# A change to a kernel

A Trainium2 kernel in Tile. Each change is traced through the code before it is run; then its result is given, and at the end why.

## The inputs

From the reference program:

~~~python
D_MODEL = 1024
BATCH = 1
SEQ = 1024
DEPTH = 1
N_META = 16
BLOCK = 128
PAD_FRONT = BLOCK - N_META
WINDOW = 128
A_HEADS = 4
A_QK_DIM = 64
A_V_DIM = 2 * A_QK_DIM
A_WIDTH = A_HEADS * A_V_DIM
B_HEADS = 8
B_KV_HEADS = 2
B_GROUP = B_HEADS // B_KV_HEADS
B_HEAD_DIM = 64
B_WIDTH = B_HEADS * B_HEAD_DIM
B_KV_WIDTH = B_KV_HEADS * B_HEAD_DIM
N_BUCKETS = 32
MAX_DISTANCE = 128
N_BIAS_HEADS = A_HEADS + B_HEADS
EPS = 1e-6
NEG = -1e30
COLS = [A_HEADS * 2 * A_QK_DIM, A_HEADS * 2 * A_QK_DIM, A_WIDTH, A_WIDTH,
        B_WIDTH, B_KV_WIDTH, B_KV_WIDTH, B_WIDTH, D_MODEL, D_MODEL]
SPLITS = [int(v) for v in np.cumsum(COLS)[:-1]]
D_IN = int(sum(COLS))
kernel_name = "hybrid_diffattn_swa_gated_encoder"
_drawn_inputs = setup_inputs
def setup_inputs(seed: int = 0) -> dict:
    key = jax.random.key(seed)
    ks = jax.random.split(key, 20)
    f32 = jnp.float32
    nrm = lambda k, shape, s: jax.random.normal(k, shape, f32) * s
    return {
        "x": nrm(ks[0], (BATCH, SEQ, D_MODEL), 1.0),
        "meta_tokens": nrm(ks[1], (N_META, D_MODEL), 1.0),
        "rel_bias": nrm(ks[2], (N_BUCKETS, N_BIAS_HEADS), 0.5),
        "pre_norm_g": 1.0 + nrm(ks[3], (DEPTH, D_MODEL), 0.01),
        "w_in": nrm(ks[4], (DEPTH, D_MODEL, D_IN), D_MODEL ** -0.5),
        "b_in": nrm(ks[5], (DEPTH, D_IN), 0.01),
        "lambda_q1": nrm(ks[6], (DEPTH, A_QK_DIM), 0.1),
        "lambda_k1": nrm(ks[7], (DEPTH, A_QK_DIM), 0.1),
        "lambda_q2": nrm(ks[8], (DEPTH, A_QK_DIM), 0.1),
        "lambda_k2": nrm(ks[9], (DEPTH, A_QK_DIM), 0.1),
        "subln_g": 1.0 + nrm(ks[10], (DEPTH, A_V_DIM), 0.01),
        "sink": nrm(ks[11], (DEPTH, B_HEADS), 0.5),
        "w_out_a": nrm(ks[12], (DEPTH, A_WIDTH, D_MODEL), A_WIDTH ** -0.5),
        "w_out_b": nrm(ks[13], (DEPTH, B_WIDTH, D_MODEL), B_WIDTH ** -0.5),
        "w_out": nrm(ks[14], (DEPTH, D_MODEL, D_MODEL), D_MODEL ** -0.5),
        "post_norm_g": 1.0 + nrm(ks[15], (DEPTH, D_MODEL), 0.01),
    }
def setup_inputs(seed=0):
    import zlib
    import numpy as np
    out = dict(_drawn_inputs(seed))
    spreads = {}
    factors = {'pre_norm_g': 3.955,
     'lambda_q1': 2.953,
     'lambda_k2': 8.0,
     'subln_g': 42.779,
     'sink': 64.0,
     'post_norm_g': 46.146,
     'b_in': 4.591}
    for name, (base, spread) in spreads.items():
        noise = np.random.default_rng([zlib.crc32(name.encode()), seed]).standard_normal(out[name].shape)
        drawn = base * np.exp(spread * noise) if base else spread * noise
        out[name] = __import__('jax').numpy.asarray(drawn.astype(out[name].dtype))
    for name, factor in factors.items():
        out[name] = (out[name] * factor).astype(out[name].dtype)
    return out
~~~

## The kernel

This version passes the check below.

~~~python
import math
from contextlib import ExitStack
from functools import partial
import numpy as np
import concourse.bass as bass
import concourse.tile as tile
from concourse import mybir
from concourse.masks import make_identity
F32 = mybir.dt.float32
F32R = mybir.dt.float32r
AF = mybir.ActivationFunctionType
ALU = mybir.AluOpType
AX = mybir.AxisListType
P = 128
D = 1024
KC = D // P
T = 1024
MT = 16
C = MT + T
SPLIT = MT + 512
NB = T // P
HA = 4
EPS = 1e-6
LAM_INIT = 0.2
NEG = -1e30
QA, KA, VA, ZA, QB, KB, VB, ZB, GA, GB = 0, 512, 1024, 1536, 2048, 2560, 2688, 2816, 3328, 4352
DIN = 5376
NBIN = DIN // P
LA = 2064
LB = 512
LT = LA + LB
UW = 1936
KCH = ((0, 264), (264, 264), (528, 512))
KCH4 = ((0, 264), (264, 264), (528, 256), (784, 256))
QCH = ((16, 512), (528, 512))
SCH = ((0, 348), (348, 346), (694, 346))
BIG = 3.0e38
AHEAD = 3
def _t5_bucket(rel):
    edges = (8, 12, 16, 23, 32, 46, 64, 91)
    n = abs(rel)
    if n < 8:
        b = n
    else:
        b = 7 + sum(n >= e for e in edges)
    return b + (16 if rel > 0 else 0)
def _onehot():
    m = np.zeros((33, LT), np.float32)
    for t in range(LA - 1):
        m[_t5_bucket(t - 1039), t] = 1.0
    for t in range(LB - 1):
        rel = t - 255
        if abs(rel) <= 128:
            m[_t5_bucket(rel), LA + t] = 1.0
        else:
            m[32, LA + t] = NEG
    return m
def build(tc, ins, out, dbg=None, stop=None):
    with ExitStack() as ctx:
        _body(ctx, tc, ins, out, dbg or {}, stop)
def _body(ctx, tc, A, out, dbg, stop):
    nc = tc.nc
    pe, act, dve, pool, sp = nc.tensor, nc.scalar, nc.vector, nc.gpsimd, nc.sync
    PS = bass.MemoryType.PSUM
    const = ctx.enter_context(tc.tile_pool(name="const", bufs=1))
    dram = ctx.enter_context(tc.tile_pool(name="dram", bufs=1, space=bass.MemoryType.DRAM))
    psmm = ctx.enter_context(tc.tile_pool(name="psmm", bufs=2, space=PS))
    hpool = ctx.enter_context(tc.tile_pool(name="hpool", bufs=1))
    wpool = ctx.enter_context(tc.tile_pool(name="wpool", bufs=2))
    ident = const.tile([P, P], F32, name="ident")
    make_identity(nc, ident)
    epst = const.tile([P, 1], F32, name="epst")
    pool.memset(epst, EPS)
    eps4 = const.tile([P, 1], F32, name="eps4")
    pool.memset(eps4, 4 * EPS)
    binT = const.tile([P, NBIN], F32, name="binT")
    neglam = const.tile([P, 1], F32, name="neglam")
    nsink = const.tile([P, 8], F32, name="nsink")
    gsub = const.tile([P, 1], F32, name="gsub")
    tab_d = dram.tile([12, LT], F32, name="tab_d")
    ta_d = [dram.tile([P, LA], F32, name=f"ta_d{h}") for h in range(HA)]
    tb_d = [dram.tile([2, P, LB], F32, name=f"tb_d{c}") for c in range(4)]
    ob_d = dram.tile([4, P, T], F32, name="ob_d")
    oa_d = dram.tile([4, P, T], F32, name="oa_d")
    zb_d = dram.tile([4, P, T], F32, name="zb_d")
    hn = [[hpool.tile([P, KC, SPLIT if t == 0 else T // 2], F32R, name=f"hn{p}{t}") for t in range(2)]
          for p in range(2)]
    def hslice(part, k, st, n):
        t = 0 if st < SPLIT else 1
        o = st - t * SPLIT
        return hn[part][t][:, k, o:o + n]
    def ld(o, i):
        return sp.dma_start(o, i)
    def load_w(src, kc=KC, into=None, whole=None):
        v = src.rearrange("(k p) c -> p k c", p=P)
        his, los = into or ([], [])
        if whole is not None:
            ld(whole, v)
        for k in range(0, kc, 2):
            if k % 4 == 0 and not into:
                his.append(wpool.tile([P, 4, P], F32R, tag="wh", name="wh", bufs=4))
                los.append(wpool.tile([P, 4, P], F32R, tag="wl", name="wl", bufs=4))
            o = slice(k % 4, k % 4 + 2)
            hi, lo = his[k // 4][:, o], los[k // 4][:, o]
            if whole is None:
                raw = wpool.tile([P, 2, P], F32, tag="wr", name="wr", bufs=3)
                ld(raw, v[:, k:k + 2])
            else:
                raw = whole[:, k:k + 2]
            pool.tensor_scalar(hi, raw, 1.0, 1.0, ALU.mult, ALU.mult)
            pool.tensor_tensor(lo, raw, hi, ALU.subtract)
        return his, los
    def proj(col, chunks, evac, w=None, room=lambda: psmm.tile([P, 512], F32, tag="mm", name="mm")):
        hi, lo = w or load_w(A["w_in"][0, :, col:col + P])
        for st, n in chunks:
            ps = room()
            i = 0
            for w, part in ((hi, 0), (hi, 1), (lo, 0)):
                for k in range(KC):
                    pe.matmul(ps[:, :n], lhsT=w[k // 4][:, k % 4, :], rhs=hslice(part, k, st, n),
                              start=(i == 0), stop=(i == 3 * KC - 1))
                    i += 1
                yield
            with tc.high_priority(100):
                evac(ps, st, n, binT[:, col // P:col // P + 1])
            yield
    def rstd(ss, st, n=P):
        act.activation(st[:n, 0:1], ss, AF.Sqrt, scale=4.0 / D, bias=eps4[:n])
        dve.tensor_scalar(st[:n, 3:4], ss, -4.0 / D, -4.0 * EPS, ALU.mult, ALU.add)
        dve.reciprocal(st[:n, 1:2], st[:n, 0:1])
        dve.scalar_tensor_tensor(st[:n, 4:5], st[:n, 1:2], st[:n, 3:4], st[:n, 1:2], ALU.mult, ALU.mult)
        dve.scalar_tensor_tensor(st[:n, 2:3], st[:n, 4:5], 3.0, st[:n, 1:2], ALU.add, ALU.mult)
        return st[:n, 2:3]
    def run(*gens):
        for g in gens:
            for _ in g:
                pass
    cA = ExitStack()
    sbp = cA.enter_context(tc.tile_pool(name="sbp", bufs=2, side="right", reuse_waits="tile"))
    psT = cA.enter_context(tc.tile_pool(name="psT", bufs=2, space=PS))
    psV = cA.enter_context(tc.tile_pool(name="psV", bufs=1, space=PS))
    psS = cA.enter_context(tc.tile_pool(name="psS", bufs=3, space=PS))
    def kt():
        return [sbp.tile([P, 2, C], F32R, tag="K", name="K", bufs=4) for _ in range(2)]
    def vt():
        return [sbp.tile([P, 9, P], F32R, tag="V", name="V", bufs=4) for _ in range(2)]
    def qt():
        return sbp.tile([P, 2, T], F32R, tag="Q", name="Q", bufs=2)
    KB_ = kt()
    VB_ = vt()
    xts = {}
    def load_x(b):
        xt = sbp.tile([P, D], F32, tag=("sb", "oT")[b % 5 > 2], name="xt", bufs=(3, 2)[b % 5 > 2])
        if b < 0:
            ld(xt[:MT], A["meta_tokens"])
        else:
            ld(xt, A["x"][0, b * P:(b + 1) * P, :])
        xts[b] = xt
    tc.keep_in_program_order(act.preload_act_table_set("sqrt_and_others"))
    order = [0, 1, -1, 2, 3, 4, 5, 6, 7]
    load_x(0)
    load_x(1)
    gb = sbp.tile([P, D], F32, tag="Q", name="gb", bufs=2)
    ld(gb, A["pre_norm_g"].partition_broadcast(P).rearrange("p o d -> p (o d)"))
    load_x(-1)
    bin_raw = sbp.tile([NBIN, P], F32, tag="am", name="bin_raw", bufs=1)
    pool.dma_start(bin_raw, A["b_in"].rearrange("o (c p) -> (o c) p", p=P))
    rb = const.tile([33, 12], F32, name="rb")
    rbs = const.tile([33, 2, 12], F32R, name="rbs")
    pool.memset(rb[32:33], 1.0)
    pool.dma_start(rb[:32], A["rel_bias"])
    oh = [sbp.tile([33, LT // 2], F32, tag="U", name="oh") for _ in range(2)]
    for j in range(2):
        pool.dma_start(oh[j], A["onehot"][:, j * (LT // 2):(j + 1) * (LT // 2)])
    pins = {}
    def pinned(eng, ins):
        if eng in pins:
            tc.add_manual_dep(ins.ins, pins[eng].ins.name, mybir.DependencyInfo(
                mybir.DependencyClass.NoSync, mybir.DependencyReason.DATA), reason="norm first")
    xss = {}
    def norm_block(b):
        n = MT if b < 0 else P
        xt = xts.pop(b)
        xs = sbp.tile([P, D], F32, tag=("ah", "al")[b % 2], name="xs")
        st = sbp.tile([P, 8], F32, tag="st", name="st", bufs=9)
        pins[act] = act.activation(xs[:n], xt[:n], AF.Square, accum_out=st[:n, 5:6])
        r = rstd(st[:n, 5:6], st, n)
        pins[dve] = dve.scalar_tensor_tensor(xs[:n], xt[:n], r, gb[:n], ALU.mult, ALU.mult)
        xss[b] = xs
    def turn_block(b):
        n = MT if b < 0 else P
        xs = xss.pop(b)
        t = 0 if b < 4 else 1
        o = 0 if b < 0 else (MT + b * P - t * SPLIT)
        for h in range(2):
            pt = (psT, psS)[h].tile([P, 4, P], F32, tag=("pT", "s")[h], name="pt")
            for k in range(4):
                kk = h * 4 + k
                pe.transpose(out=pt[:, k, :n], in_=xs[:n, kk * P:(kk + 1) * P], identity=ident[:n, :n])
            hi = hn[0][t][:, h * 4:h * 4 + 4, o:o + n]
            lo = hn[1][t][:, h * 4:h * 4 + 4, o:o + n]
            act.activation(hi, pt[:, :, :n], AF.Copy)
            dve.tensor_tensor(lo, pt[:, :, :n], hi, ALU.subtract)
    half = LT // 2
    hots = []
    def prepare():
        dve.tensor_copy(rbs[:, 0], rb)
        dve.tensor_tensor(rbs[:, 1], rb, rbs[:, 0], ALU.subtract)
        for j in range(2):
            hot = sbp.tile([33, half], F32R, tag="K", name="hot", bufs=4)
            pool.tensor_scalar(hot, oh[j], 1.0, 1.0, ALU.mult, ALU.mult)
            hots.append(hot)
    def tables():
        for j in range(2):
            hot = hots[j]
            tab = sbp.tile([12, half], F32, tag="U", name="tab")
            for s in range(0, half, 512):
                w = min(512, half - s)
                pb = psS.tile([P, 512], F32, tag="s", name="pb")
                for x in range(2):
                    pe.matmul(pb[:12, :w], lhsT=rbs[:, x], rhs=hot[:, s:s + w], start=(x == 0), stop=(x == 1))
                act.activation(tab[:, s:s + w], pb[:12, :w], AF.Copy, scale=8.0)
            act.dma_start(tab_d[:, j * half:(j + 1) * half], tab)
        b_copy(0)
        b_copy(1)
    def b_copy(c):
        r = tab_d[HA + 2 * c:HA + 2 * c + 2, LA:]
        act.dma_start(tb_d[c], bass.AP(r.tensor, r.offset, [[LT, 2], [0, P], [1, LB]]))
    def a_copy(h):
        r = tab_d[h, :LA]
        act.dma_start(ta_d[h], bass.AP(r.tensor, r.offset, [[0, P], [1, LA]]))
    onesm = const.tile([P, P], F32, name="onesm")
    pool.memset(onesm, 1.0 / P)
    def q_proj(col, Q, w=None):
        def evac(ps, st, n, b):
            o = st - MT
            act.activation(Q[:64, 0, o:o + n], ps[:64, :n], AF.Identity, bias=b[:64])
            act.activation(Q[64:, 1, o:o + n], ps[64:, :n], AF.Identity, bias=b[64:])
            dve.scalar_tensor_tensor(Q[64:, 0, o:o + n], ps[:64, :n], b[:64], Q[:64, 0, o:o + n],
                                     ALU.add, ALU.subtract)
            dve.scalar_tensor_tensor(Q[:64, 1, o:o + n], ps[64:, :n], b[64:], Q[64:, 1, o:o + n],
                                     ALU.add, ALU.subtract)
        yield from proj(col, QCH, evac, w)
    def k_proj(col, KH, KL, w=None):
        def evac(ps, st, n, b):
            for m in range(2):
                r = slice(64 * m, 64 * m + 64)
                hi = KH[r, m, st:st + n]
                x = act.activation(hi, ps[r, :n], AF.Identity, bias=b[r])
                y = dve.scalar_tensor_tensor(KL[r, m, st:st + n], ps[r, :n], b[r], hi, ALU.add, ALU.subtract)
                if w is not None:
                    pinned(act, x)
                    pinned(dve, y)
        yield from proj(col, KCH if w is None else KCH4, evac, w)
        for X in (KH, KL):
            Xf = X.bitcast(F32)
            act.dma_start(Xf[64:, 0], Xf[:64, 0])
            act.dma_start(Xf[:64, 1], Xf[64:, 1])
        yield
    def v_proj(col, put, w=None):
        vT = sbp.tile([P, C], F32, tag="oT", name="vT")
        def evac(ps, st, n, b):
            x = act.activation(vT[:, st:st + n], ps[:, :n], AF.Identity, bias=b)
            if w is not None:
                pinned(act, x)
        yield from proj(col, KCH if w is None else KCH4, evac, w)
        for b0, nb, rows in ((0, 4, P), (4, 4, P), (8, 1, MT)):
            pt = psT.tile([P, 4, P], F32, tag="pT", name="pT")
            for j in range(nb):
                o = 0 if b0 == 8 else MT + (b0 + j) * P
                pe.transpose(out=pt[:rows, j, :], in_=vT[:, o:o + rows], identity=ident)
            put(pt[:rows, :nb], b0, nb, rows)
            yield
    def put_a(VH, VL):
        def put(pt, b0, nb, rows):
            hi = VH[:rows, b0:b0 + nb]
            act.activation(hi, pt, AF.Copy)
            dve.tensor_tensor(VL[:rows, b0:b0 + nb], pt, hi, ALU.subtract)
        return put
    def put_b(VB):
        def put(pt, b0, nb, rows):
            for g in range(2):
                src = pt[:, :, 64 * g:64 * g + 64]
                hi = VB[g][:rows, b0:b0 + nb, :64]
                act.activation(hi, src, AF.Copy)
                dve.tensor_tensor(VB[g][:rows, b0:b0 + nb, 64:], src, hi, ALU.subtract)
        return put
    def take(gens, n):
        while n > 0 and gens:
            try:
                next(gens[0])
                n -= 1
            except StopIteration:
                gens.pop(0)
    def b_table(c):
        TB = sbp.tile([P, 2, 384], F32, tag="U", name="TB")
        ld(TB, bass.AP(tb_d[c].tensor, tb_d[c].offset + 127, [[LB - 1, P], [P * LB, 2], [1, 384]]))
        return TB
    def b_scores(c, i, Q, KH, KL, TB):
        g = c // 2
        k0, j0 = (0, 112) if i == 0 else (128 * i - 112, 0)
        W = min(384 - j0, C - k0)
        sb = sbp.tile([P, 2, 388], F32, tag="sb", name="sb", bufs=3)
        st = sbp.tile([P, 8], F32, tag="st", name="st", bufs=9)
        pool.tensor_copy(sb[:, :, 0], nsink[:, 2 * c:2 * c + 2])
        for j in range(2):
            s = psS.tile([P, 512], F32, tag="s", name="s")[:, :W]
            q = Q[:, j, i * P:(i + 1) * P]
            pe.matmul(s, lhsT=q, rhs=KH[:, g, k0:k0 + W], start=True, stop=False)
            pe.matmul(s, lhsT=q, rhs=KL[:, g, k0:k0 + W], start=False, stop=True)
            dve.tensor_tensor_reduce(out=sb[:, j, 1:W + 1], in0=s, in1=TB[:, j, j0:j0 + W], scale=-0.125,
                                     scalar=nsink[:, 2 * c + j:2 * c + j + 1], op0=ALU.add, op1=ALU.min,
                                     accum_out=st[:, j:j + 1])
            act.activation(sb[:, j, :W + 1], sb[:, j, :W + 1], AF.Exp, bias=st[:, j:j + 1], scale=-1.0,
                           accum_out=st[:, 2 + j:3 + j])
        dve.reciprocal(st[:, 4:6], st[:, 2:4])
        for j in range(2):
            pool.tensor_scalar(sb[:, j, 1:W + 1], sb[:, j, 1:W + 1], st[:, 4 + j:5 + j], 1.0, ALU.mult, ALU.mult)
        return sb
    def b_trans(i, sb):
        ah = sbp.tile([P, 4, 256], F32R, tag="ah", name="ah")
        al = sbp.tile([P, 4, 256], F32R, tag="al", name="al")
        if i == 0:
            blocks = ((17, P, 0), (17 + P, P, 1), (1, MT, 8))
        else:
            blocks = tuple((1 + P * j, P, i - 1 + j) for j in range(3 if i < NB - 1 else 2))
        for x in range(0, len(blocks), 2):
            pt = psT.tile([P, 2, 256], F32, tag="pT", name="pT")
            sub = blocks[x:x + 2]
            for y, (o, rows, _) in enumerate(sub):
                for j in range(2):
                    pe.transpose(out=pt[:rows, y, j * P:(j + 1) * P], in_=sb[:, j, o:o + rows], identity=ident)
            rows, n = sub[0][1], len(sub)
            act.activation(ah[:rows, x:x + n], pt[:rows, :n], AF.Copy)
            dve.tensor_tensor(al[:rows, x:x + n], pt[:rows, :n], ah[:rows, x:x + n], ALU.subtract)
        return ah, al, blocks
    def b_values(i, ah, al, blocks, VB, ob):
        pv = psV.tile([P, 512], F32, tag="pv", name="pv")
        n, last = 0, 2 * len(blocks) - 1
        for a in (ah, al):
            for x, (_, rows, blk) in enumerate(blocks):
                pe.matmul(pv[:, :256], lhsT=VB[:rows, blk, :], rhs=a[:rows, x, :], start=(n == 0), stop=(n == last))
                n += 1
        t = sbp.tile([P, 256], F32, tag="sq", name="bt", bufs=1)[:64]
        act.activation(t, pv[64:, :256], AF.Copy)
        for j in range(2):
            dve.tensor_tensor(ob[64 * j:64 * j + 64, i * P:(i + 1) * P], pv[:64, j * P:(j + 1) * P],
                              t[:, j * P:(j + 1) * P], ALU.add)
    def wtiles(tag):
        parts = [sbp.tile([P, KC, P], F32R, tag="V", name=tag, bufs=4) for _ in range(2)]
        return [[x[:, 4 * j:4 * j + 4] for j in range(2)] for x in parts]
    def whole():
        return sbp.tile([P, KC, P], F32, tag="K", name="wraw", bufs=4)
    W3 = [load_w(A["w_in"][0, :, KB:KB + P], whole=whole())]
    load_x(2)
    W3.append(load_w(A["w_in"][0, :, VB:VB + P], whole=whole()))
    load_x(3)
    Q = qt()
    first = []
    for j, b in enumerate(order):
        with tc.high_priority(150):
            for x in order[:AHEAD] if j == 0 else order[j + AHEAD - 1:j + AHEAD]:
                norm_block(x)
            turn_block(b)
        if j == 0:
            pb = psV.tile([P, 512], F32, tag="pv", name="pb")
            pe.transpose(out=pb[:, :NBIN], in_=bin_raw, identity=ident[:NBIN, :NBIN])
            dve.tensor_copy(binT, pb[:, :NBIN])
        if j + 5 < len(order):
            load_x(order[j + 5])
        if j == 2:
            first = [k_proj(KB, *KB_, w=W3[0]), v_proj(VB, put_b(VB_), w=W3[1])]
        if j == 6:
            lam4 = sbp.tile([P, 4, 64], F32, tag="r0", name="lam4", bufs=1)
            for m, n in enumerate(("lambda_q1", "lambda_k1", "lambda_q2", "lambda_k2")):
                ld(lam4[:, m], A[n].partition_broadcast(P).rearrange("p o d -> p (o d)"))
            ld(nsink, A["sink"].partition_broadcast(P).rearrange("p o d -> p (o d)"))
            ld(gsub, A["subln_g"].rearrange("o p -> p o"))
            dve.tensor_scalar(nsink, nsink, -1.0, None, ALU.mult)
            dve.tensor_scalar(gsub, gsub, -0.5 * (1.0 - LAM_INIT), None, ALU.mult)
            lj = sbp.tile([P, 64], F32, tag="sq", name="lj", bufs=1)
            ls = const.tile([P, 2], F32, name="ls")
            for m in range(2):
                dve.tensor_tensor(lj, lam4[:, 2 * m], lam4[:, 2 * m + 1], ALU.mult)
                dve.tensor_reduce(ls[:, m:m + 1], lj, AX.X, ALU.add)
        if j == 2:
            prepare()
        if j == 4:
            tables()
        if b == -1:
            W3.append(load_w(A["w_in"][0, :, QB:QB + P], into=wtiles("wq")))
            first.append(q_proj(QB, Q, W3[2]))
        if b == -1 or b > 1 and b % 2:
            for x, g in enumerate(first):
                if x < 2 or b in (3, 7):
                    for _ in range(4):
                        next(g)
    tc.keep_in_program_order(act.preload_act_table_set("natural_log_exp_and_others"))
    tc.keep_in_program_order(act.activation(ls, ls, AF.Exp))
    dve.tensor_tensor(neglam, ls[:, 1:2], ls[:, 0:1], ALU.subtract)
    dve.tensor_scalar(neglam, neglam, -LAM_INIT, None, ALU.add)
    TB = b_table(0)
    run(*first)
    KA_, VA_, QA_ = kt(), vt(), None
    late = []
    def flush(n=0):
        while len(late) > n:
            late.pop(0)()
    def b_step(i, sb, VB, ob, c):
        x = b_trans(i, sb)
        def values():
            b_values(i, *x, VB, ob)
            if i == NB - 1:
                act.dma_start(ob_d[c], ob)
        late.append(values)
    prev = None
    if True:
        for c in range(4):
            fill = []
            if c < 3:
                Qn = qt()
                TBn = b_table(c + 1)
                fill.append(q_proj(QB + P * (c + 1), Qn))
            else:
                QA_ = qt()
                fill.append(q_proj(QA, QA_))
            if c == 0:
                fill.append(v_proj(VA, put_a(*VA_)))
            if c == 2:
                fill.append(k_proj(KA, *KA_))
            steps = {0: 24, 1: 8, 2: 21, 3: 8}[c]
            ob = sbp.tile([P, T], F32, tag="oT", name="ob")
            if c < 2:
                b_copy(c + 2)
            else:
                a_copy(c - 2)
            for i in range(NB):
                cur = b_scores(c, i, Q, *KB_, TB)
                take(fill, (steps + NB - 1) // NB // 2)
                flush(1)
                if prev is not None:
                    prev()
                prev = partial(b_step, i, cur, VB_[c // 2], ob, c)
                take(fill, (steps + NB - 1) // NB - (steps + NB - 1) // NB // 2)
            run(*fill)
            if c < 3:
                Q, TB = Qn, TBn
    if stop == "B":
        cA.close()
        return
    def a_table(h):
        U = sbp.tile([P, UW], F32, tag="U", name="U")
        ld(U, bass.AP(ta_d[h].tensor, ta_d[h].offset + 127, [[LA - 1, P], [1, UW]]))
        return U
    def a_scores(i, Q, KH, KL, U, fill):
        st = sbp.tile([P, 8], F32, tag="st", name="st", bufs=9)
        sbs = []
        for m in range(2):
            q = Q[:, m, i * P:(i + 1) * P]
            sb = sbp.tile([P, C], F32, tag="sb", name="sb", bufs=3)
            u0 = 896 - P * i
            lim = BIG
            for o, n in SCH:
                s = psS.tile([P, 512], F32, tag="s", name="s")[:, :n]
                pe.matmul(s, lhsT=q, rhs=KH[:, m, o:o + n], start=True, stop=False)
                pe.matmul(s, lhsT=q, rhs=KL[:, m, o:o + n], start=False, stop=True)
                dve.tensor_tensor_reduce(out=sb[:, o:o + n], in0=s, in1=U[:, u0 + o:u0 + o + n], scale=-0.125,
                                         scalar=lim, op0=ALU.add, op1=ALU.min, accum_out=st[:, m:m + 1])
                lim = st[:, m:m + 1]
            act.activation(sb, sb, AF.Exp, bias=st[:, m:m + 1], scale=-1.0, accum_out=st[:, 2 + m:3 + m])
            if m == 0:
                take(fill, 1)
            sbs.append(sb)
        dve.reciprocal(st[:, 4:6], st[:, 2:4])
        dve.tensor_tensor(st[:, 6:7], st[:, 5:6], neglam, ALU.mult)
        pool.tensor_scalar(sbs[1], sbs[1], st[:, 6:7], 1.0, ALU.mult, ALU.mult)
        dve.scalar_tensor_tensor(sbs[0], sbs[0], st[:, 4:5], sbs[1], ALU.mult, ALU.add)
        return sbs[0]
    def a_trans(i, sb, box):
        if i % 2 == 0:
            box[:] = [sbp.tile([P, 4, 256], F32R, tag=t, name=t) for t in ("ah", "ah", "al", "al")]
            box.append(sbp.tile([MT, 2, 256], F32R, tag="am", name="am", bufs=1))
        h0, h1, l0, l1, am = box
        r = slice((i % 2) * P, (i % 2) * P + P)
        pt = psT.tile([P, 512], F32, tag="pT", name="pT")
        pe.transpose(out=pt[:MT, :P], in_=sb[:, :MT], identity=ident)
        act.activation(am[:, 0, r], pt[:MT, :P], AF.Copy)
        dve.tensor_tensor(am[:, 1, r], pt[:MT, :P], am[:, 0, r], ALU.subtract)
        for x, (hi, lo) in enumerate(((h0, l0), (h1, l1))):
            pt = psT.tile([P, 4, P], F32, tag="pT", name="pT")
            for j in range(4):
                o = MT + (4 * x + j) * P
                pe.transpose(out=pt[:, j], in_=sb[:, o:o + P], identity=ident)
            act.activation(hi[:, :, r], pt, AF.Copy)
            dve.tensor_tensor(lo[:, :, r], pt, hi[:, :, r], ALU.subtract)
        return box
    def a_values(i, box, VH, VL, oT):
        h0, h1, l0, l1, am = box
        pv = psV.tile([P, 512], F32, tag="pv", name="pv")
        o = pv[:, :256]
        n = 0
        for V, tiles, m in ((VH, (h0, h1), 0), (VL, (h0, h1), 0), (VH, (l0, l1), 1)):
            for blk in range(9):
                if blk < 8:
                    lhsT, rhs = V[:, blk, :], tiles[blk // 4][:, blk % 4, :]
                else:
                    lhsT, rhs = V[:MT, 8, :], am[:, m, :]
                pe.matmul(o, lhsT=lhsT, rhs=rhs, start=(n == 0), stop=(n == 26))
                n += 1
        oc = oT[:, (i - 1) * P:(i + 1) * P]
        sq = sbp.tile([P, 256], F32, tag="sq", name="sq", bufs=1)
        r0 = sbp.tile([P, 256], F32, tag="r0", name="r0", bufs=1)
        act.activation(oc, o, AF.Copy)
        act.activation(sq, o, AF.Square)
        return pv, oc, sq, r0
    def a_norm(pv, oc, sq, r0):
        ms = pv[:, 256:]
        pe.matmul(ms, lhsT=onesm, rhs=sq, start=True, stop=True)
        act.activation(r0, ms, AF.Ln, bias=epst)
        act.activation(r0, r0, AF.Exp, scale=-0.5)
        tt = sq
        dve.scalar_tensor_tensor(tt, ms, EPS, r0, ALU.add, ALU.mult)
        dve.tensor_tensor(tt, tt, r0, ALU.mult)
        dve.scalar_tensor_tensor(tt, tt, 3.0, r0, ALU.subtract, ALU.mult)
        dve.scalar_tensor_tensor(oc, oc, gsub, tt, ALU.mult, ALU.mult)
    def z_proj(j):
        z = sbp.tile([P, T], F32, tag="U", name="z")
        def evac(ps, st, n, b):
            act.activation(z[:, st - MT:st - MT + n], ps[:, :n], AF.Identity, bias=b)
        yield from proj(ZB + P * j, QCH, evac)
        act.dma_start(zb_d[j], z)
        yield
    box = []
    def a_step(h, i, sb, V, oT):
        a_trans(i, sb, box)
        if i % 2:
            b_ = list(box)
            def values():
                x = a_values(i, b_, *V, oT)
                def norm():
                    a_norm(*x)
                    if i == NB - 1:
                        act.dma_start(oa_d[h], oT)
                late.append(norm)
            late.append(values)
    U = a_table(0)
    K, V, Q = KA_, VA_, QA_
    if True:
        for h in range(HA):
            fill = []
            if h < HA - 1:
                Kn, Vn, Qn, Un = kt(), vt(), qt(), a_table(h + 1)
                if h + 2 < HA:
                    a_copy(h + 2)
                o = P * (h + 1)
                fill = [v_proj(VA + o, put_a(*Vn)), k_proj(KA + o, *Kn), q_proj(QA + o, Qn)]
            else:
                fill = [z_proj(j) for j in range(4)]
            oT = sbp.tile([P, T], F32, tag="oT", name="oT")
            for i in range(NB):
                cur = a_scores(i, Q, *K, U, fill)
                take(fill, 1)
                if late:
                    late.pop(0)()
                if prev is not None:
                    prev()
                prev = partial(a_step, h, i, cur, V, oT)
                take(fill, 3)
            if h == HA - 1:
                prev()
                flush()
            run(*fill)
            if h < HA - 1:
                K, V, Q, U = Kn, Vn, Qn, Un
    cA.close()
    if stop == "A":
        return
    SEVEN = (
        ("P1", (("p1", "P1"),)),
        ("P2", (("c11", "p1", "P2"),)),
        ("P6", (("u2", "p1", "P6"),)),
        ("P5", (("u4", "u2", "P5"),)),
        ("P3", (("c12", "u4", "P3"),)),
        ("P7", (("u3", "u2", "P7"), ("c22", "u3", "P5"))),
        ("P4", (("c21", "u3", "P4"),)))
    FIRST = (
        ("P1", (("p1", "P1"),)),
        ("P2", (("c11", "p1", "P2"),)),
        ("P3", ()),
        ("P6", (("u2", "p1", "P6"),)),
        ("P5", (("u4", "u2", "P5"), ("c12", "u4", "P3"))),
        ("P7", (("u3", "u2", "P7"), ("c22", "u3", "P5"))),
        ("P4", (("c21", "u3", "P4"),)))
    LAST = (
        ("P4", ()),
        ("P6", (("p6", "P6"),)),
        ("P5", (("u4", "p6", "P5"),)),
        ("P7", (("u3", "p6", "P7"), ("u5", "u3", "P5"), ("u6", "u3", "P4"))),
        ("P1", (("p1", "P1"), ("c22", "u5", "P1"), ("c21", "u6", "P1"), ("u7", "u4", "P1"))),
        ("P3", (("c12", "u7", "P3"),)),
        ("P2", (("c11", "p1", "P2"),)))
    H = T // 2
    mixp = ctx.enter_context(tc.tile_pool(name="mixp", bufs=1, reuse_waits="tile"))
    TB = mixp.tile([P, KC + 1, T], F32, name="TB")
    turn = [0]
    def tl():
        turn[0] += 1
        return TB[:, turn[0] % (KC + 1)]
    ga_d = dram.tile([4, P, T], F32, name="ga_d")
    gb_d = dram.tile([4, P, T], F32, name="gb_d")
    sg_d = dram.tile([KC, P, T], F32, name="sg_d")
    first = [True]
    def sigmoid(o, i, b=0.0):
        if first[0]:
            tc.keep_in_program_order(act.preload_act_table_set("sigmoid_and_others"))
        x = act.activation(o, i, AF.Sigmoid, bias=b)
        if first[0]:
            tc.keep_in_program_order(x)
            first[0] = False
    tp = ctx.enter_context(tc.tile_pool(name="tp", bufs=1, reuse_waits="tile"))
    psP = ctx.enter_context(tc.tile_pool(name="psP", bufs=6, reuse_waits="tile", space=PS))
    cG = ExitStack()
    gp = cG.enter_context(tc.tile_pool(name="gp", bufs=1, side="right", reuse_waits="tile"))
    def product():
        return psP.tile([P, H], F32, tag="pp", name="pp")
    t1, t2, t4 = [[tp.tile([P, 4, H], F32R, tag=f"t{n}{p}", name=f"t{n}{p}") for p in range(2)] for n in (1, 2, 4)]
    b11 = [hn[p][0][:, 0:4, MT:] for p in range(2)]
    b21 = [hn[p][0][:, 4:8, MT:] for p in range(2)]
    b12 = t3 = [hn[p][1][:, 0:4] for p in range(2)]
    b22 = [hn[p][1][:, 4:8] for p in range(2)]
    add, sub = ALU.add, ALU.subtract
    def split(t, x, k=slice(None), lo_eng=pool):
        act.activation(t[0][:, k], x, AF.Copy)
        lo_eng.tensor_tensor(t[1][:, k], x, t[0][:, k], sub)
    def combos():
        def halves(f):
            for j in range(2):
                k = slice(2 * j, 2 * j + 2)
                x = tl().rearrange("p (k t) -> p k t", k=2)
                f(x, k, j)
                yield
                xs[j] = x
        xs = [None, None]
        def f1(x, k, j):
            dve.tensor_tensor(x, b12[0][:, k], b11[0][:, k], sub)
            dve.tensor_tensor(x, x, b12[1][:, k], add)
            dve.tensor_tensor(x, x, b11[1][:, k], sub)
            split(t1, x, k)
        def f2(x, k, j):
            dve.tensor_tensor(x, b22[0][:, k], xs[j], sub)
            dve.tensor_tensor(x, x, b22[1][:, k], add)
            split(t2, x, k)
        def f4(x, k, j):
            dve.tensor_tensor(x, b21[0][:, k], xs[j], sub)
            dve.tensor_tensor(x, x, b21[1][:, k], add)
            split(t4, x, k)
        def f3(x, k, j):
            dve.tensor_tensor(x, b22[0][:, k], b12[0][:, k], sub)
            dve.tensor_tensor(x, x, b22[1][:, k], add)
            dve.tensor_tensor(x, x, b12[1][:, k], sub)
        for f in (f1, f2, f4, f3):
            yield from halves(f)
        for j in range(2):
            split(t3, xs[j], slice(2 * j, 2 * j + 2))
        yield
    def seven(steps, a, b, room, wroom, result, tmp=None, between={}, cut=None):
        val = dict(P1=a["a11"], P2=a["a12"], P4=a["a22"])
        def total(n, x, y, op):
            val[n] = wroom.tile([P, 4, P], F32, tag="ws", name="ws", bufs=3)
            dve.tensor_tensor(val[n], x, y, op)
        def operand(n):
            if n in ("P5", "P6", "P3") and "P5" not in val:
                total("P5", a["a21"], a["a22"], add)
            if n in ("P6", "P3") and "P6" not in val:
                total("P6", val["P5"], a["a11"], sub)
            if n == "P3":
                total(n, a["a12"], val["P6"], sub)
            if n == "P7":
                total(n, a["a11"], a["a21"], sub)
            hi = wpool.tile([P, 4, P], F32R, tag="wh", name="wh", bufs=4)
            lo = wpool.tile([P, 4, P], F32R, tag="wl", name="wl", bufs=4)
            split((hi, lo), val[n])
            return hi, lo
        x = {}
        for n, ops in steps:
            run(between.get(n, ()))
            hi, lo = operand(n)
            for cs in (slice(0, H),) if n != cut else (slice(0, H // 2), slice(H // 2, H)):
                x[n] = product()
                i = 0
                for w, part in ((hi, 0), (hi, 1), (lo, 0)):
                    for k in range(4):
                        pe.matmul(x[n][:, cs], lhsT=w[:, k], rhs=b[n][part][:, k, cs], start=(i == 0), stop=(i == 11))
                        i += 1
                for o, *src in ops:
                    if cs.start == 0:
                        x[o] = (tmp and tmp(o)) or room.tile([P, H], F32, tag="c", name="c", bufs=4 if tmp else 6)
                    src = [x[y][:, cs] for y in src]
                    if len(src) == 1:
                        act.activation(x[o][:, cs], src[0], AF.Copy)
                    else:
                        dve.tensor_tensor(x[o][:, cs], *src, add)
                    if o[0] == "c":
                        result(o, x[o][:, cs], cs)
            yield
    IN = dict(P1=b11, P2=b21, P3=b22, P4=t4, P5=t1, P6=t2, P7=t3)
    def gate_a(j, o, g):
        def evac(h, v, b):
            t = slice(h * H, h * H + H)
            sg = gp.tile([P, H], F32, tag="c", name="c", bufs=6)
            sigmoid(sg, v, b)
            dve.scalar_tensor_tensor(sg, v, b, sg, ALU.add, ALU.mult)
            dve.tensor_tensor(g[:, t], sg, o[:, t], ALU.mult)
            if h:
                act.dma_start(ga_d[j], g)
        return evac
    def gate_b(j):
        z, o, s = tl(), tl(), tl()
        ld(z, zb_d[j])
        ld(o, ob_d[j])
        sigmoid(s, z)
        dve.tensor_tensor(z, z, s, ALU.mult)
        dve.tensor_tensor(z, z, o, ALU.mult)
        act.dma_start(gb_d[j], z)
    pieces = combos()
    for j in range(4):
        o, g = tl(), tl()
        ld(o, oa_d[j])
        ev = gate_a(j, o, g)
        def evac(ps, st, n, b):
            if st == QCH[0][0]:
                next(pieces)
                next(pieces)
            ev((st - MT) // H, ps, b)
        run(proj(ZA + P * j, QCH, evac, **({"room": product} if j else {})))
    def gates(col, m, to, done=None, steps=SEVEN, between={}):
        col += P * m
        v = A["w_in"][0, :, col:col + 2 * P].rearrange("(j k p) c -> j p k c", p=P, j=2)
        a = {}
        for j in range(2):
            r = gp.tile([P, 4, 2 * P], F32, tag="wr4", name="wr4", bufs=3)
            ld(r, v[j])
            for i in range(2):
                a[f"a{i + 1}{j + 1}"] = r[:, :, i * P:i * P + P]
        count = [0, 0]
        def result(o, v, _):
            c, h = int(o[1]) - 1, int(o[2]) - 1
            sigmoid(to[c][:, h * H:h * H + H], v, binT[:, col // P + c:col // P + c + 1])
            count[c] += 1
            if done and count[c] == 2:
                done(c)
        run(seven(steps, a, IN, gp, gp, result, between=between))
    for p in range(4):
        s = [tl(), tl()]
        gates(GA, 2 * p, s, lambda c: act.dma_start(sg_d[2 * p + c], s[c]), between={} if p else {"P6": pieces})
        gate_b(p)
    for p in range(4):
        gates(GB, 2 * p, [TB[:, 2 * p + c] for c in range(2)], steps=LAST if p == 3 else SEVEN)
    cG.close()
    room = [tp.tile([P, 2, T], F32, tag=f"t4{p}", name="room") for p in range(2)]
    room = [room[j // 2][:, j % 2] for j in range(4)]
    GBs = [[t[p] for t in (t2, t1)] for p in range(2)]
    GAs = [hpool.tile([P, 4, T], F32R, tag=f"hn{p}0", name=f"ga{p}") for p in range(2)]
    GAs = [[x[:, :, h * H:h * H + H] for h in range(2)] for x in GAs]
    def gated(src, G):
        for j in range(4):
            ld(room[j], src[j])
        for h in range(2):
            for j in range(4):
                split([G[p][h] for p in range(2)], room[j][:, h * H:h * H + H], j, dve)
    def mix(br, m):
        (hi,), (lo,) = load_w(A[("w_out_b", "w_out_a")[br]][0, :, m * P:(m + 1) * P], 4)
        gh, gl = (GBs, GAs)[br]
        if br:
            ld(room[m % 4], sg_d[m])
        for h in range(2):
            t = slice(h * H, h * H + H)
            py = product()
            i = 0
            for w, g in ((hi, gh), (hi, gl), (lo, gh)):
                for k in range(4):
                    pe.matmul(py, lhsT=w[:, k, :], rhs=g[h][:, k], start=(i == 0), stop=(i == 11))
                    i += 1
            acc = TB[:, m, t]
            if br == 0:
                dve.tensor_tensor(acc, py, acc, ALU.mult)
            else:
                sg = room[m % 4][:, t]
                dve.tensor_tensor(sg, py, sg, ALU.mult)
                dve.tensor_tensor(acc, acc, sg, add)
    gated(gb_d, GBs)
    gated(ga_d, GAs)
    wsp = ctx.enter_context(tc.tile_pool(name="wsp", bufs=1, side="right", reuse_waits="tile"))
    rp = ExitStack()
    rw = rp.enter_context(tc.tile_pool(name="rw", bufs=1, side="right", reuse_waits="tile"))
    W = {}
    for j, i in ((0, 0), (0, 1), (1, 1), (1, 0)):
        W[j, i] = rw.tile([P, 4, H], F32, name=f"w{j}{i}")
        ld(W[j, i], A["w_out"][0, j * H:j * H + H, i * H:i * H + H].rearrange("(k p) c -> p k c", p=P))
    w11, w12, w21, w22 = W[0, 0], W[0, 1], W[1, 0], W[1, 1]
    k2 = [slice(0, 2), slice(2, 4)]
    def both(f, *x):
        for k in k2:
            f(*(y[:, k] for y in x))
    def tt(op):
        return lambda o, a, b: dve.tensor_tensor(o, a, b, op)
    def sp2(t, x, e=dve):
        for k in k2:
            split(t, x[:, k], k, e)
    o11, o21, o22, o2 = b12, b22, t2, t1
    work = [lambda: sp2(o11, w11), lambda: both(tt(sub), w11, w12, w11), lambda: both(tt(sub), w12, w22, w12),
            lambda: sp2(o21, w21)]
    for m in range(KC):
        mix(0, m)
        if m % 2:
            work.pop(0)()
    work = [lambda: sp2(o22, w22), lambda: both(tt(sub), w22, w22, w11), lambda: both(tt(sub), w21, w21, w22),
            lambda: sp2(o2, w22)]
    for m in range(KC):
        mix(1, m)
        if m % 2:
            work.pop(0)()
    o13 = [hpool.tile([P, KC, H], F32R, tag=f"hn{p}0", name=f"o13{p}") for p in range(2)]
    o1, o3 = [[x[:, 4 * i:4 * i + 4] for x in o13] for i in range(2)]
    t4 = [tp.tile([P, 4, H], F32R, tag=f"t4{p}", name=f"t4{p}") for p in range(2)]
    sp2(o1, w11)
    sp2(o3, w12)
    sp2(t4, w21)
    rp.close()
    OUT = dict(P1=o11, P2=o21, P3=o22, P4=t4, P5=o1, P6=o2, P7=o3)
    with tc.tile_pool(name="fp", bufs=2, side="right", reuse_waits="tile") as fp:
        pg = TB[:, KC]
        ld(pg, A["post_norm_g"].partition_broadcast(P).rearrange("p o d -> p (o d)"))
        sqrt = [True]
        def out_pair(p):
            a = {f"a{i + 1}{j + 1}": TB[:, 4 * j:4 * j + 4, (2 * p + i) * P:(2 * p + i + 1) * P] for i in range(2) for j in range(2)}
            st, y, x, n, rest = {}, {}, {}, [0, 0], []
            def block(i):
                if i not in y:
                    st[i] = fp.tile([P, 9], F32, tag="fs", name="fs", bufs=4)
                    y[i] = fp.tile([P, D], F32, tag="fy", name="fy", bufs=3)
                return y[i]
            def tmp(o):
                if o[0] == "c":
                    return block(int(o[1]) - 1)[:, H * (int(o[2]) - 1):H * int(o[2])]
            def result(o, v, cs):
                i, t = int(o[1]) - 1, int(o[2]) - 1
                b = 2 * p + i
                yb, s = block(i), st[i]
                c = slice(t * H + cs.start, t * H + cs.stop)
                junk = fp.tile([P, H], F32, tag="junk", name="junk", bufs=1)
                act.activation(junk[:, cs], v, AF.Square, accum_out=s[:, 6 + n[i]:7 + n[i]])
                last = p == 3 and i == 1
                (pool if last else dve).tensor_tensor(yb[:, c], v, pg[:, c], ALU.mult)
                n[i] += 1
                if n[i] == 2:
                    x[i] = fp.tile([P, D], F32, tag="fx", name="fx")
                    ld(x[i], A["x"][0, b * P:(b + 1) * P, :])
                    dve.tensor_tensor(s[:, 5:6], s[:, 6:7], s[:, 7:8], add)
                if last and n[i] in (1, 3):
                    rest.pop(0)()
                if n[i] < 2 + last:
                    return
                if last:
                    dve.tensor_tensor(s[:, 5:6], s[:, 5:6], s[:, 8:9], add)
                if sqrt[0]:
                    tc.keep_in_program_order(act.preload_act_table_set("sqrt_and_others"))
                    sqrt[0] = False
                r = rstd(s[:, 5:6], s)
                def half(t):
                    c = slice(t * H, t * H + H)
                    dve.scalar_tensor_tensor(yb[:, c], yb[:, c], r, x[i][:, c], ALU.mult, add)
                    if p == 3:
                        act.dma_start(out[0, b * P:(b + 1) * P, c], yb[:, c])
                    elif t == 0:
                        act.dma_start(out[0, b * P:(b + 1) * P, :], yb)
                for t in (1, 0):
                    if p == 3 and i == 0:
                        rest.append(partial(half, t))
                    else:
                        half(t)
            return seven(SEVEN if p else FIRST, a, OUT, fp, wsp, result, tmp, cut="P4" if p == 3 else None)
        for p in range(4):
            run(out_pair(p))
_INS = ['x', 'meta_tokens', 'rel_bias', 'pre_norm_g', 'w_in', 'b_in', 'lambda_q1', 'lambda_k1', 'lambda_q2',
        'lambda_k2', 'subln_g', 'sink', 'w_out_a', 'w_out_b', 'w_out', 'post_norm_g']
_OUTS = [((1, T, D), 'float32')]
def kernel(**inputs):
    import concourse.bacc as _bacc
    from concourse.bass_utils import run_bass_kernel_spmd as _run
    nc = _bacc.Bacc("TRN2", target_bir_lowering=False, num_devices=1)
    arrays, aps = {}, {}
    data = {n: np.ascontiguousarray(inputs[n]) for n in _INS}
    data["onehot"] = _onehot()
    for n, a in data.items():
        arrays[f"in_{n}_dram"] = a
        aps[n] = nc.dram_tensor(f"in_{n}_dram", a.shape, mybir.dt.from_np(a.dtype), kind="ExternalInput").ap()
    shape, dtype = _OUTS[0]
    out = nc.dram_tensor("out_0_dram", shape, mybir.dt.from_np(np.dtype(dtype)), kind="ExternalOutput").ap()
    with tile.TileContext(nc) as tc:
        build(tc, aps, out)
    r = _run(nc, [arrays], core_ids=[0])
    return r.results[0]["out_0_dram"]
~~~

## The check

Each version is built for the chip and then run in the instruction-level simulator with its race detector on. The run must end, and the outputs must be finite and agree with the reference within bounds. A version can fail by a data race, a semaphore race, a deadlock, NaN or inf, wrong values, a read of memory that it has not written, or a refusal by the build. The simulator fills memory that was never written with NaN and refuses most reads of bytes that still belong to an earlier tile. Tile gives a tile its slot at its first write; tiles of one tag take their slots in the order in which the code first writes them, while other ready work may be reordered; a deadlock over slots is found when the kernel is built. The race detector takes semaphore waits and drains, with what follows from them, as order. Queue order serves between TensorE's matmuls and transposes, except in the row-tile case below; on another engine it does not order a compute instruction's write after an earlier compute instruction's read, whatever the distance. It also counts as data races, when nothing orders them, two engines on one PSUM bank and 32-partition quadrant, reads included; two matmuls from different row tiles of one tiling mode into one bank and quadrant; and two Pool instructions in which different Q7 cores both read or both write the same 16 partitions, the cores being counted from each operand's start partition. A wait on an engine's compute instruction covers its earlier compute instructions. Most reads of SBUF or PSUM bytes last written under another tensor's name are refused, padding included.

## Change 1, to the kernel above

~~~diff
--- before.py
+++ after.py
@@ -231,6 +231,12 @@
         act.dma_start(ta_d[h], bass.AP(r.tensor, r.offset, [[0, P], [1, LA]]))
     onesm = const.tile([P, P], F32, name="onesm")
     pool.memset(onesm, 1.0 / P)
+    zero = const.tile([80, 256], F32, name="zero")
+    pool.memset(zero, 0.0)
+    vm = [const.tile([80, P], F32R, name=f"vm{j}") for j in range(2)]
+    am = const.tile([80, 256], F32R, name="am")
+    for x in (*vm, am):
+        pool.tensor_scalar(x, zero[:, :x.shape[1]], 1.0, 1.0, ALU.mult, ALU.mult)
     def q_proj(col, Q, w=None):
         def evac(ps, st, n, b):
             o = st - MT
@@ -271,8 +277,14 @@
                 pe.transpose(out=pt[:rows, j, :], in_=vT[:, o:o + rows], identity=ident)
             put(pt[:rows, :nb], b0, nb, rows)
             yield
-    def put_a(VH, VL):
+    def put_a(VH, VL, VM):
         def put(pt, b0, nb, rows):
+            if b0 == 8:
+                src = pt[:, 0]
+                act.activation(VM[:MT], src, AF.Copy)
+                act.activation(VM[64:80], src, AF.Copy)
+                dve.tensor_tensor(VM[32:48], src, VM[:MT], ALU.subtract)
+                return
             hi = VH[:rows, b0:b0 + nb]
             act.activation(hi, pt, AF.Copy)
             dve.tensor_tensor(VL[:rows, b0:b0 + nb], pt, hi, ALU.subtract)
@@ -401,7 +413,7 @@
     dve.tensor_scalar(neglam, neglam, -LAM_INIT, None, ALU.add)
     TB = b_table(0)
     run(*first)
-    KA_, VA_, QA_ = kt(), vt(), None
+    KA_, VA_, QA_ = kt(), vt() + [vm[0]], None
     late = []
     def flush(n=0):
         while len(late) > n:
@@ -479,13 +491,13 @@
     def a_trans(i, sb, box):
         if i % 2 == 0:
             box[:] = [sbp.tile([P, 4, 256], F32R, tag=t, name=t) for t in ("ah", "ah", "al", "al")]
-            box.append(sbp.tile([MT, 2, 256], F32R, tag="am", name="am", bufs=1))
-        h0, h1, l0, l1, am = box
+        h0, h1, l0, l1 = box
         r = slice((i % 2) * P, (i % 2) * P + P)
         pt = psT.tile([P, 512], F32, tag="pT", name="pT")
         pe.transpose(out=pt[:MT, :P], in_=sb[:, :MT], identity=ident)
-        act.activation(am[:, 0, r], pt[:MT, :P], AF.Copy)
-        dve.tensor_tensor(am[:, 1, r], pt[:MT, :P], am[:, 0, r], ALU.subtract)
+        act.activation(am[:MT, r], pt[:MT, :P], AF.Copy)
+        act.activation(am[32:48, r], pt[:MT, :P], AF.Copy)
+        dve.tensor_tensor(am[64:80, r], pt[:MT, :P], am[:MT, r], ALU.subtract)
         for x, (hi, lo) in enumerate(((h0, l0), (h1, l1))):
             pt = psT.tile([P, 4, P], F32, tag="pT", name="pT")
             for j in range(4):
@@ -494,19 +506,16 @@
             act.activation(hi[:, :, r], pt, AF.Copy)
             dve.tensor_tensor(lo[:, :, r], pt, hi[:, :, r], ALU.subtract)
         return box
-    def a_values(i, box, VH, VL, oT):
-        h0, h1, l0, l1, am = box
+    def a_values(i, box, VH, VL, VM, oT):
+        h0, h1, l0, l1 = box
         pv = psV.tile([P, 512], F32, tag="pv", name="pv")
         o = pv[:, :256]
         n = 0
-        for V, tiles, m in ((VH, (h0, h1), 0), (VL, (h0, h1), 0), (VH, (l0, l1), 1)):
-            for blk in range(9):
-                if blk < 8:
-                    lhsT, rhs = V[:, blk, :], tiles[blk // 4][:, blk % 4, :]
-                else:
-                    lhsT, rhs = V[:MT, 8, :], am[:, m, :]
-                pe.matmul(o, lhsT=lhsT, rhs=rhs, start=(n == 0), stop=(n == 26))
+        for V, tiles in ((VH, (h0, h1)), (VL, (h0, h1)), (VH, (l0, l1))):
+            for blk in range(8):
+                pe.matmul(o, lhsT=V[:, blk, :], rhs=tiles[blk // 4][:, blk % 4, :], start=(n == 0), stop=False)
                 n += 1
+        pe.matmul(o, lhsT=VM, rhs=am, start=False, stop=True)
         oc = oT[:, (i - 1) * P:(i + 1) * P]
         sq = sbp.tile([P, 256], F32, tag="sq", name="sq", bufs=1)
         r0 = sbp.tile([P, 256], F32, tag="r0", name="r0", bufs=1)
@@ -549,7 +558,7 @@
         for h in range(HA):
             fill = []
             if h < HA - 1:
-                Kn, Vn, Qn, Un = kt(), vt(), qt(), a_table(h + 1)
+                Kn, Vn, Qn, Un = kt(), vt() + [vm[(h + 1) % 2]], qt(), a_table(h + 1)
                 if h + 2 < HA:
                     a_copy(h + 2)
                 o = P * (h + 1)
~~~

### Trace

1. The diff, hunk by hunk.
   - Hunk 1: five new `const` tiles. `zero` is [80,256] F32, `vm0` and `vm1` are [80,128] F32R, and `am` is [80,256] F32R. A Pool memset and three Pool `tensor_scalar` fill them.
   - Hunk 2: `put_a` takes `VM`. For `b0 == 8` it writes rows 0:16, 64:80 and 32:48 of it.
   - Hunk 3: `VA_` gains `vm[0]`.
   - Hunk 4: `a_trans` drops the `sbp` tile of tag "am" and writes three row groups of the shared `am`.
   - Hunk 5: `a_values` runs 24 matmuls plus one with K=80, in place of 27.
   - Hunk 6: `Vn` gains `vm[(h + 1) % 2]`.

2. Does the merged product have the right terms? VM holds VH at 0:16, VL at 32:48 and VH at 64:80. `am` holds hi, hi and lo at the same rows. Rows 16:32 and 48:64 are zero on both sides from `pool.tensor_scalar(x, zero[:, :x.shape[1]], ...)`. The sum is VH·hi + VL·hi + VH·lo, which are the three removed `blk == 8` terms. Values agree.

3. Are the accumulation flags complete? n runs 0 to 23 with `start=(n == 0)`, and the K=80 matmul has `start=False, stop=True`. All write `pv[:, :256]` in one bank, 256 fp32 wide. The first clears the bits and the rest add. The group is closed before `a_norm` starts its own in columns 256:.

4. Are operands legal? Starts are partitions 0, 32 and 64, with 16 rows each. `dve.tensor_tensor(VM[32:48], src, VM[:MT], ...)` has one PSUM input and one SBUF input, so at most one comes from PSUM. Pool touches only SBUF. The SBUF operand starts at quadrant 0 and is the only SBUF tensor input, so the two-quadrant hang does not arise. The K=80 stationary and moving operands both start at partition 0. `src = pt[:, 0]` is [16,128] and matches.

5. Names and arity: `am` is no longer assigned inside `a_trans` or `a_values`, so it resolves to the `_body` tile. `put_a(*VA_)` passes three, and `a_values(i, b_, *V, oT)` passes VH, VL, VM. `box` has four entries and is unpacked into four.

6. Can a second pair overwrite `am` before the first pair's matmul is traced? Head 0: two callbacks remain from phase B. i=0 pops one and `b_step(7)` appends one, i=1 pops one, i=2 pops one and `a_step(1)` appends `values`. i=3 pops `values`, then `prev()` runs `a_trans(2)`. The read is written before the next write, so Tile orders them by the tile's access history. At a head boundary, `a_step(7)` runs in iteration 0 of the next head, and its `values` is popped in iteration 1 ahead of `a_trans(0)`. The order holds there too.

7. Is `vm` reused too early? Head h fills `vm[(h+1)%2]`, last used by head h-1, whose final values are traced at iteration 1 of head h. `v_proj` needs 12 yields for the chunks and 2 for the large blocks before the b0=8 `put`. Each iteration takes 5, so the write comes in iteration 2. That closes it; head 3 reads `vm[1]`, filled during head 2.

8. Space. Growth is 1024 + 512 + 512 + 1024 = 3072 bytes in `const`. The tag "am" remains for `bin_raw` ([42,128], 512 bytes) and falls from 2048 to 512. Net growth while `sbp` is open is 1536. The total must be formed, with small tiles padded to 32 bytes.
   - `const` before: 512 ident, 32+32, binT 192, neglam 32, nsink 32, gsub 32, rb 64, rbs 96, onesm 512, ls 32 = 1568. After: 4640.
   - `hpool`: 2·(8·528·4 + 8·512·4) = 2·(16896 + 16384) = 66560.
   - `wpool`: wh 4·2048, wl 4·2048, wr 3·1024 = 19456.
   - `sbp`: K 4·8320 = 33280; V 4·4608 = 18432; Q 2·8192 = 16384; sb 3·4160 = 12480; oT 2·4160 = 8320; U 2·7744 = 15488; ah 8192; al 8192; st 9·32 = 288; sq 1024; r0 1024. Sum 123104. With am: 125152 before, 123616 after.

9. Totals at that point: before 1568 + 66560 + 19456 + 125152 = 212736. After 4640 + 66560 + 19456 + 123616 = 214272. The Trainium skill, in the SBUF page, gives 224 KiB active per partition minus 16 KiB for DMA descriptors, about 208 KiB, which is 212992. The old total fits with 256 bytes left; the new one exceeds it by 1280.

10. Can the padding guess alter this? The unpadded `const` before is 512+4+4+168+4+32+4+48+96+512+8 = 1392, only 176 less. The new total would still be 214096, over by 1104. The new tiles are exact multiples of 32.

11. A second peak: after `cG.close()`, the residents are const, hpool, wpool, mixp 9·4096 = 36864, and tp 6·8192 = 49152. Right-side pools are `wsp` with ws 3·2048 = 6144 and `rw` 4·8192 = 32768. Before: 1568 + 66560 + 19456 + 36864 + 49152 + 6144 + 32768 = 212512, under by 480. After: 215584, over by 2592. Here the smaller "am" tag gives nothing back, since `sbp` is closed while `const` stays open. That two phases of the passing code both end just below 212992 supports about 208 KiB as the operative limit.

12. PSUM is unchanged at 2+2+1+3 = 8 banks in phase A.

13. Weighing: arithmetic, order, flags and operand rules all close. The space does not: at least two separate phases overrun 208 KiB with the always-open `const` pool 3072 bytes larger. This is met at build time, ahead of any execution. The remaining doubt is the exact figure behind "about 208 KiB". The forecast is that allocation fails for lack of SBUF.

Verdict before the run: the build refuses it (chance of passing: 8 in 100).

### Result

The version was refused by the build.

~~~text
ValueError: Not enough space for pool "sbp" with 120.71875 kb per partition, max_allocated=0 in MemoryType.SB. There was 119.3125 kb per partition left
  Pool allocated at kernel.py:139
  line 910, in kernel: build(tc, aps, out)
  line 59, in build: with ExitStack() as ctx:
~~~

## Trying a fix

Steps 8, 9 and 11 found it. The message's 120.71875 kb is step 8's 123616 bytes; 119.3125 kb left makes the overrun 1440, not 1280. A repair must shrink phase A and return `const` to its old size for step 11's later peak.

~~~diff
--- before.py
+++ after.py
@@ -232,10 +232,4 @@
     onesm = const.tile([P, P], F32, name="onesm")
     pool.memset(onesm, 1.0 / P)
-    zero = const.tile([80, 256], F32, name="zero")
-    pool.memset(zero, 0.0)
-    vm = [const.tile([80, P], F32R, name=f"vm{j}") for j in range(2)]
-    am = const.tile([80, 256], F32R, name="am")
-    for x in (*vm, am):
-        pool.tensor_scalar(x, zero[:, :x.shape[1]], 1.0, 1.0, ALU.mult, ALU.mult)
     def q_proj(col, Q, w=None):
         def evac(ps, st, n, b):
@@ -414,4 +408,8 @@
     TB = b_table(0)
     run(*first)
+    vm = [sbp.tile([80, P], F32R, tag="vm", name=f"vm{j}", bufs=2) for j in range(2)]
+    am = sbp.tile([80, 256], F32R, tag="am", name="am", bufs=1)
+    for x in (vm[0], vm[1], am[:, :P], am[:, P:]):
+        pool.tensor_scalar(x, onesm[:80], 0.0, 0.0, ALU.mult, ALU.mult)
     KA_, VA_, QA_ = kt(), vt() + [vm[0]], None
     late = []
~~~

`const` returns to its old size, leaving 122.3125 kb for `sbp`. Tag "am" takes 1024 bytes and "vm" 1024, so `sbp` is again 125152 bytes, 122.21875 kb, with 96 bytes spare. The later peak is unchanged too. `am` follows `bin_raw` in its slot after the last use of `bin_raw`. Finite `onesm` times zero fills every row. The remaining risk is a fault in the merged K=80 matmul that the refusal hid. Chance of passing: 87 in 100.

The patched version passed the check.

The pass confirms that `sbp` fits, that no later pool is refused, and that the merged K=80 product holds in the check; the patched version was not run on a chip. The patch cures the fault and gives up nothing of the merge. That a repair "must" return `const` to its old size is too strict: by step 11's count, and if the 160 bytes outside the trace's list are also taken in that phase, the later peak leaves room for `const` to grow by 320, as long as `const` and `sbp` together also fit in phase A.

## Why change 1 failed

The deciding rule is the message's own: a pool must fit in the space left per partition. The Trainium skill's SBUF page gives the base, about 208 KiB usable. Before the change only 96 bytes were spare in phase A. The change cut tag "am" of `sbp` only to the 512 bytes of `bin_raw`, while `const` stays open to the end of the kernel.

On a chip. The build refuses this version, so no program exists and nothing reaches a chip.

The trace in hindsight. The forecast was right. Step 8's sums decided it, with step 9's conclusion that the total does not fit: the sum of `sbp` in step 8 equals the message's figure exactly.

Step 1 is false in "five new `const` tiles": the hunk adds four, `zero`, two `vm` and `am`, as the step's own list shows. Step 9 is false in "the new one exceeds it by 1280", and its "fits with 256 bytes left" should be 96. Step 10's "over by 1104" fails likewise. Against 212992, 160 bytes lie outside the trace's list; no printed line shows what takes them.

Step 11's second overrun was not run, as the build stopped at `sbp`, and its margins of 480 and 2592 rest on the same incomplete list: if the 160 bytes are taken there too, they are 320 and 2752. The patched version does not have this overrun. The result supports the limit: it lies near enough to 208 KiB that 1536 more bytes do not fit. The patched version supports the closures on values and on the order of writes and reads of `am` and `vm`.

To carry over. When a change adds tiles to a pool that stays open over several phases, or moves them there, add up the peak in bytes of each phase in which it is open. For a moved tile, check whether the tag it left really shrinks to zero or is held up by another tile of that tag.
